# A change to a kernel

A Trainium2 kernel in raw Bass. Each change is traced through the code before it is run; then its result is given, and at the end why.

## The inputs

From the reference program:

~~~python
D_MODEL = 1024
BATCH = 1
SEQ = 256
DEPTH = 1
HEAD_DIM = 64
Q_BLOCK = 128
N_BRANCH = 4
BRANCH_WIDTH = 256
MOBA_HEADS = 4
MOBA_BLOCK = 256
MOBA_TOPK = 3
DIFF_HEADS = 4
DIFF_QK_DIM = 32
DIFF_V_DIM = 2 * DIFF_QK_DIM
SB_HEADS = 4
SWA_Q_HEADS = 4
SWA_KV_HEADS = 2
SWA_WINDOW = 128
REL_BUCKETS = 32
REL_MAX_DIST = 128
N_BIAS_HEADS = MOBA_HEADS + DIFF_HEADS + SWA_Q_HEADS
N_GROUPS = 4
EXPERTS_PER_GROUP = 8
N_EXPERTS = N_GROUPS * EXPERTS_PER_GROUP
EXPERT_TOPK = 2
D_EXPERT = 512
MOE_BLOCK = 128
NORM_EPS = 1e-6
MOBA_COLS = 3 * MOBA_HEADS * HEAD_DIM
DIFF_COLS = DIFF_HEADS * (4 * DIFF_QK_DIM + DIFF_V_DIM)
SB_COLS = 3 * SB_HEADS * HEAD_DIM
SWA_COLS = (SWA_Q_HEADS + 2 * SWA_KV_HEADS) * HEAD_DIM
IN_COLS = MOBA_COLS + DIFF_COLS + SB_COLS + SWA_COLS
kernel_name = "hybrid_gated_moba_diff_stickbreak_swa_hmoe"
_drawn_inputs = setup_inputs
def setup_inputs(seed: int = 0) -> dict:
    key = jax.random.key(seed)
    ks = jax.random.split(key, 24)
    def nrm(k, shape, scale):
        return jax.random.normal(k, shape, jnp.float32) * scale
    return {
        "x": nrm(ks[0], (BATCH, SEQ, D_MODEL), 1.0),
        "rel_bias": nrm(ks[1], (REL_BUCKETS, N_BIAS_HEADS), 0.5),
        "g_mix": 1.0 + nrm(ks[2], (DEPTH, D_MODEL), 0.02),
        "w_in": nrm(ks[3], (DEPTH, D_MODEL, IN_COLS), D_MODEL ** -0.5),
        "diff_lq1": nrm(ks[4], (DEPTH, DIFF_QK_DIM), 0.1),
        "diff_lk1": nrm(ks[5], (DEPTH, DIFF_QK_DIM), 0.1),
        "diff_lq2": nrm(ks[6], (DEPTH, DIFF_QK_DIM), 0.1),
        "diff_lk2": nrm(ks[7], (DEPTH, DIFF_QK_DIM), 0.1),
        "diff_subln": 1.0 + nrm(ks[8], (DEPTH, DIFF_V_DIM), 0.02),
        "swa_sinks": nrm(ks[9], (DEPTH, SWA_Q_HEADS), 1.0),
        "w_gate": nrm(ks[10], (DEPTH, N_BRANCH, D_MODEL, D_MODEL), D_MODEL ** -0.5),
        "w_br": nrm(ks[11], (DEPTH, N_BRANCH, BRANCH_WIDTH, D_MODEL), BRANCH_WIDTH ** -0.5),
        "w_o": nrm(ks[12], (DEPTH, D_MODEL, D_MODEL), D_MODEL ** -0.5),
        "g_ffn": 1.0 + nrm(ks[13], (DEPTH, D_MODEL), 0.02),
        "w_route_group": nrm(ks[14], (DEPTH, D_MODEL, N_GROUPS), D_MODEL ** -0.5),
        "b_route_group": nrm(ks[15], (DEPTH, N_GROUPS), 0.01),
        "w_route_expert": nrm(ks[16], (DEPTH, D_MODEL, N_EXPERTS), D_MODEL ** -0.5),
        "b_route_expert": nrm(ks[17], (DEPTH, N_EXPERTS), 0.01),
        "w1": nrm(ks[18], (DEPTH, N_EXPERTS, D_MODEL, D_EXPERT), D_MODEL ** -0.5),
        "w3": nrm(ks[19], (DEPTH, N_EXPERTS, D_MODEL, D_EXPERT), D_MODEL ** -0.5),
        "w2": nrm(ks[20], (DEPTH, N_EXPERTS, D_EXPERT, D_MODEL), D_EXPERT ** -0.5),
        "g_final": 1.0 + nrm(ks[21], (D_MODEL,), 0.02),
    }
def setup_inputs(seed=0):
    import zlib
    import numpy as np
    out = dict(_drawn_inputs(seed))
    spreads = {}
    factors = {'diff_subln': 9.782,
     'swa_sinks': 45.652,
     'b_route_group': 64.0,
     'b_route_expert': 4.767,
     'g_final': 7.523,
     'g_ffn': 3.242}
    for name, (base, spread) in spreads.items():
        noise = np.random.default_rng([zlib.crc32(name.encode()), seed]).standard_normal(out[name].shape)
        drawn = base * np.exp(spread * noise) if base else spread * noise
        out[name] = jnp.asarray(drawn.astype(out[name].dtype))
    for name, factor in factors.items():
        out[name] = (out[name] * factor).astype(out[name].dtype)
    return out
~~~

## The kernel

This version passes the check below. Parts that the changes do not touch are left out, as marked.

~~~python
from contextlib import ExitStack
import concourse.bass as bass
# ... lines 3 to 8 stand in the diff
AX = mybir.AxisListType.X
P = 128
TOK = 256
NT = TOK // P
D = 1024
KD = D // P
HD = 64
EPS = 1e-6
BANK = 512
NEG = 1.0e30
C_ID, C_GE, C_LT, C_ONE, C_SLOT, C_IOTA, C_DIAG = 0, 128, 256, 384, 512, 576, 608
C_EPS, C_UNIT, C_W = 992, 993, 994
CAP = 64
NG, EPG = 4, 8
NE = NG * EPG
DE = 512
CE = DE // P
PAIRS = NE // 2
BLOCKS = TOK // CAP
UNIT = 4096
RING, RING1 = 9, 5
FIRST = 7
PAIR_UNITS = 6
PEEL = 2
STEP = 3
LOOPS = 4
MAP = 3 * P
TILE_COLS = [(0, P), (P, MAP)]
A_, B_, C_BR, D_ = range(4)
# ... lines 38 to 53 left out
def hybrid_decoder_layer(nc, a, out):
    blocks = projection_blocks()
    ends = [max(i for i, b in enumerate(blocks) if b[0] == u) + 1 for u in range(6)]
# ... lines 57 to 61 left out
    slot_uses = [n if k < RING1 else 0 for k, n in enumerate(slot_uses)]
    where = {x: u for u, x in enumerate(stream)}
    split = [x for x in stream if x[0] != "br"]
# ... lines 65 to 71 stand in the diff
                offset = at[0]
                at[0] += (size + 31) // 32 * 32
            return nc.alloc_sbuf_tensor_at(name, list(shape), dt, offset=offset)
        sem = lambda name: ctx.enter_context(nc.semaphore(name))
# ... lines 76 to 85 stand in the diff
        gmix = place("gmix", [P, KD])
        gffn = place("gffn", [P, KD])
        sub = place("sub", [P, HD])
        sinks = place("sinks", [P, 4])
        nsink = place("nsink", [P, 4])
# ... lines 91 to 96 stand in the diff
        esink = place("esink", [P, 2, 2])
        shared = at[0]
        ring_at = 229344 - RING * UNIT * 4
        units = [place(f"unit{s}", [P, UNIT], offset=ring_at + 4 * UNIT * ((s + 2) % RING)) for s in range(RING)]
        low = [place(f"low{s}", [P, KD, BANK], F32R, offset=ring_at + 4 * UNIT * ((s + 2) % RING)) for s in range(RING1)]
        high = [place(f"high{i}", [P, KD, BANK], F32R, offset=ring_at + 4 * UNIT * (RING1 + i + 2)) for i in range(2)]
# ... lines 103 to 108 left out
        hT_lo = place("hT_lo", [P, KD, TOK], F32R)
# ... lines 110 to 114 left out
        at[0] = ring_at
        qk = place("qk", [P, 16, TOK])
        bias = place("bias", [P, 12, TOK])
# ... lines 118 to 120 left out
        at[0] = shared
        xT = place("xT", [P, KD, P])
        sg = place("sg", [P, DE])
# ... lines 124 to 130 stand in the diff
        ge = place("ge", [P, NT, NG])
        eg = place("eg", [P, NT, NG])
        cg = place("cg", [P, NT, NG])
        ohg = place("ohg", [P, NT, NG])
        em = place("em", [P, NT, NE])
# ... lines 136 to 142 stand in the diff
        most = place("most", [P, 1])
        flag = place("flag", [P, 1], I32)
        gfin = place("gfin", [P, D])
        assert at[0] <= ring_at
        dram_vec = nc.dram_tensor("dram_vec", (12, MAP), F32, kind="Internal").ap()
        ident = cst[:, C_ID:C_ID + P]
        at_or_after = cst[:, C_GE:C_GE + P]
        before = cst[:, C_LT:C_LT + P]
        ones = cst[:, C_ONE:C_ONE + P]
        slot_no = cst[:, C_SLOT:C_SLOT + CAP]
# ... lines 153 to 163 stand in the diff
            w = units[u % RING1][:].rearrange("p (k n) -> p k n", k=KD)[:, ks, :]
            hi, lo = high[xi % 2][:, ks, :], low[u % RING1][:, ks, :]
            if split[xi] != ("in", 5, 0):
                return [(w, hi, lo)]
            out = []
            for kv in range(2):
                twice = lambda ap: ap[:, :, kv * P:(kv + 1) * P].rearrange("p k (g d) -> p k g d", g=2)
                src = w[:, :, TOK + kv * HD:TOK + (kv + 1) * HD].unsqueeze(2).broadcast_to([P, 4, 2, HD])
                out.append((src, twice(hi), twice(lo)))
            return out + [(w[:, :, 384:], hi[:, :, 384:], lo[:, :, 384:])]
        def part_free(eng, xi):
            if xi >= 2:
                kind, i, n = split[xi - 2]
                if kind == "in":
                    eng.wait_ge(s["proj"], ends[i])
# ... lines 179 to 185 stand in the diff
            last.then_inc(s["high"], 1)
        def low_part(eng, ops, xi, half):
            eng.wait_ge(s["high"], 2 * xi + half + 1)
            for w, hi, lo in parts(xi, half):
                last = ops.tensor_tensor(lo, w, hi.bitcast(F32), ALU.subtract)
            last.then_inc(s["low"], 1)
# ... lines 192 to 194 left out
        main, over = moe_sems("moe"), moe_sems("over")
        s_over_unit = [sem(f"s_over_unit{i}") for i in range(PAIR_UNITS)]
        s_over_slot = sem("s_over_slot")
        def arrived(eng, unit):
            eng.wait_ge(s_unit[unit % RING1], 16 * (unit // RING1 + 1))
        def slot_of(n):
            return (n + FIRST) % RING
        def unit_value(n, i=0):
            k = slot_of(n)
            first = (k - FIRST) % RING
            return i * (16 * PAIR_UNITS * STEP // RING) + 16 * (slot_uses[k] + (n - first) // RING + 1)
        def free_of(n, i=0):
            p, r = divmod(n, PAIR_UNITS)
            p = i * STEP + p
            return ((main["A"], p + 1), (main["B"], p + 1), (main["Y"], 2 * p + 2))[r // 2]
        def expert_source(r, expert):
            w = (a["w1"], a["w3"], a["w2"])[r // 2]
            e = expert + r % 2
            rows = CE if r >= 4 else KD
            return w[0, bass.ds(e, 1)].rearrange("e (p k) n -> p (e k) n", p=P, k=rows)
        def unit_view(k, r):
            return units[k][:].rearrange("p (k n) -> p k n", k=(CE if r >= 4 else KD))
        block = ctx.enter_context(nc.Block())
        @block.sync
        def _(sp):
# ... lines 220 to 242 left out
            for u, (kind, i, n) in enumerate(stream):
# ... lines 244 to 246 left out
                if kind == "in":
                    wide = min(BANK, 2816 - BANK * i)
                    src = w_in[:, :, BANK * i:BANK * i + wide]
                    dst = dst[:].rearrange("p (k n) -> p k n", k=KD)[:, :, BANK - wide:]
                elif kind == "gate":
                    src = a["w_gate"][0, i].rearrange("(p k) n -> p k n", k=KD)[:, :, BANK * n:BANK * (n + 1)]
                    dst = dst[:].rearrange("p (k n) -> p k n", k=KD)
                elif kind == "br":
                    src = a["w_br"][0, i].rearrange("(c p) n -> p c n", p=P)
                    dst = dst[:, 0:2 * D].rearrange("p (c n) -> p c n", c=2)
# ... lines 257 to 262 stand in the diff
                    k = slot_of(n)
                    if k < RING1:
                        released(max(u for u in range(len(stream)) if u % RING1 == k))
                    elif k < FIRST:
                        sp.wait_ge(s["wo"], 4)
                    else:
                        sp.wait_ge(s["pv"], 16)
                else:
                    sp.wait_ge(*free_of(n - RING, i))
                p, r = divmod(n, PAIR_UNITS)
                sp.dma_start(unit_view(slot_of(n), r), expert_source(r, (i * STEP + p) * 2)).then_inc(s_unit[slot_of(n)], 16)
            head = 2 * PAIR_UNITS
            for n in range(head):
                load_expert_unit(n)
            span = STEP * PAIR_UNITS
# ... lines 278 to 285 stand in the diff
                sp.wait_ge(main["Y"], 2 * PAIRS)
                with sp.Fori(0, BLOCKS - 1) as b:
                    with sp.Fori(0, PAIRS) as p:
                        sp.wait_ge(over["comb"], b * PAIRS + p + 1)
# ... lines 290 to 302 stand in the diff
            pool.dma_start(bias[:], bass.AP(dram_vec.tensor, 0, [[1, P], [MAP, 12], [1, TOK]])).then_inc(s["biasT"], 16)
# ... lines 304 to 310 stand in the diff
            chain = [0]
            def link(ins):
                chain[0] += 1
                ins.then_inc(s["chain_a"], 1)
                act.wait_ge(s["chain_a"], chain[0])
            act.dma_start(gffn[:], a["g_ffn"][0].rearrange("(p k) -> p k", k=KD)).then_inc(s["wr"], 16)
            act.dma_start(wr[:, :, 0:NG], a["w_route_group"][0].rearrange("(p k) n -> p k n", k=KD)).then_inc(s["wr"], 16)
            act.dma_start(wr[:, :, NG:], a["w_route_expert"][0].rearrange("(p k) n -> p k n", k=KD)).then_inc(s["wr"], 16)
            act.dma_start(rbias[:, 0:NG], a["b_route_group"][0].partition_broadcast(P)).then_inc(s["wr"], 16)
            act.dma_start(rbias[:, NG:], a["b_route_expert"][0].partition_broadcast(P)).then_inc(s["wr"], 16)
            def root(n, src, scale, dst, done):
                act.wait_ge(s["sums"], n)
                nc.scalar.activation(dst, src, ACT.Sqrt, bias=eps, scale=scale).then_inc(done, 1)
            act.wait_ge(s["cst"], 16)
            for t in range(NT):
                root(t + 1, ss[:, t:t + 1], 1.0 / D, rs[:, t:t + 1], s["rms"])
            def block_out(i):
                unit, col, kind, to, scale = blocks[i]
                src = bank[i % 8][:, 0:TOK]
                if kind in "TK":
                    return qk[:, to, :], src, scale
# ... lines 332 to 346 stand in the diff
                for i in range(ends[u - 1] if u else 0, ends[u]):
                    if i % 2 == 0:
                        act.wait_ge(s["proj"], i + 1)
                        dst, src, scale = block_out(i)
                        nc.scalar.activation(dst, src, ACT.Copy, scale=scale).then_inc(s["projA"], 1)
# ... lines 352 to 383 left out
            for st in range(16):
# ... lines 385 to 401 left out
                nc.scalar.activation(sig[:, t, n * BANK:(n + 1) * BANK], bank[4 + st % 2][:], ACT.Tanh,
                                     scale=0.5).then_inc(s["tanh"], 1)
                if st == 7:
                    act.wait_ge(s["bsq"], 1)
                    nc.scalar.activation(lsum[:].rearrange("p a b t -> p (a b t)"), lsum[:].rearrange("p a b t -> p (a b t)"),
                                         ACT.Sqrt, bias=eps, scale=1.0 / HD).then_inc(s["brms"], 1)
            for half in range(2):
                high_part(act, 15, half)
            for j in range(4):
                act.wait_ge(s["mTps"], j + 1)
# ... lines 412 to 418 stand in the diff
            nc.scalar.activation(m[:, 6, :], m[:, 5, :], ACT.Exp).then_inc(s["e2"], 1)
            def experts(z, p, first=False):
                act.wait_ge(z["A"], p + 1)
# ... lines 422 to 439 left out
            act.wait_ge(s["flag"], 1)
            crowded = act.value_load(flag[0:1, 0:1])
            with act.If(crowded > CAP):
                with act.Fori(0, BLOCKS - 1) as b:
                    with act.Fori(0, PAIRS) as p:
                        q = b * PAIRS + p
# ... lines 446 to 453 stand in the diff
            def link(ins):
                chain[0] += 1
                ins.then_inc(s["chain_d"], 1)
                dve.wait_ge(s["chain_d"], chain[0])
            def squares(t, junk):
                nc.vector.tensor_tensor_reduce(out=junk, in0=x[:, t, :], in1=x[:, t, :], scale=1.0, scalar=0.0,
                                               op0=ALU.mult, op1=ALU.add, accum_out=ss[:, t:t + 1]).then_inc(s["sums"], 1)
            def normalise(t, n, done):
                dve.wait_ge(s["rms"], n)
                link(nc.vector.reciprocal(rs[:, t:t + 1], rs[:, t:t + 1]))
                nc.vector.tensor_scalar(hk[:, t, :, :], x[:, t, :].rearrange("p (q k) -> p k q", k=KD),
                                        rs[:, t:t + 1], None, ALU.mult).then_inc(done, 1)
            def scaled(dst, src, g, done):
                nc.vector.tensor_tensor(dst, src, g.unsqueeze(2).broadcast_to([P, 2, TOK]), ALU.mult).then_inc(done, 1)
            for t in range(NT):
                dve.wait_ge(s_x[t], 16)
                squares(t, hk[:, t].rearrange("p k q -> p (k q)"))
            for t in range(NT):
                normalise(t, t + 1, s["hk"])
# ... lines 473 to 478 stand in the diff
                    last = nc.vector.scalar_tensor_tensor(out=hT_lo[:, k, :], in0=bank[j][:, (k % 2) * TOK:(k % 2 + 1) * TOK],
# ... lines 480 to 488 stand in the diff
            link(nc.vector.tensor_scalar(nsink[:], sinks[:], -1.0, None, ALU.mult))
            dve.wait_ge(s["lame"], 1)
# ... lines 491 to 493 left out
            def block_out(i):
                unit, col, kind, to, scale = blocks[i]
                src = bank[i % 8][:, 0:TOK]
# ... lines 497 to 535 left out
            def difference(st):
# ... lines 537 to 544 left out
                for t, (c0, c1) in enumerate(TILE_COLS):
                    last = nc.vector.scalar_tensor_tensor(out=pr[:, 0, c0:c1], in0=pr[:, 0, c0:c1],
# ... lines 547 to 557 left out
                nc.vector.tensor_tensor(pr[:, 0, :], pr[:, 0, :], bank[2][:, 0:MAP], ALU.subtract).then_inc(s["dd"], 1)
# ... lines 559 to 581 left out
                nc.vector.tensor_reduce(rms, sq, AX, ALU.add).then_inc(s["bsq"], 1)
# ... lines 583 to 591 left out
                nc.vector.tensor_copy(oT[:].rearrange("p c t -> p (c t)"), bank[7][:]).then_inc(s["oTs"], 1)
# ... lines 593 to 605 left out
                    nc.vector.tensor_tensor(merged[:, t, cols], merged[:, t, cols], chunk, ALU.add).then_inc(s["mrg"], 1)
# ... lines 607 to 632 left out
            for j in range(4):
                dve.wait_ge(s["mTh"], j + 1)
                pair = slice(2 * j, 2 * j + 2)
# ... lines 636 to 661 stand in the diff
            link(V.tensor_scalar(cg[:], ge[:], 0.0, -float(NE), ALU.is_equal, ALU.mult))
            link(V.tensor_tensor(cg[:], cg[:], iota(NG), ALU.add))
            link(V.tensor_reduce(m[:, 1, :], cg[:], AX, ALU.min))
            link(V.tensor_tensor(ohg[:], cg[:], t4(m[:, 1, :]), ALU.is_equal))
            dve.wait_ge(s["e2"], 1)
# ... lines 667 to 683 left out
            V.tensor_tensor(asg[:], oh1[:], oh2[:], ALU.add).then_inc(s["asg"], 1)
            V.tensor_tensor(m[:, 5, :], m[:, 4, :], m[:, 3, :], ALU.subtract).then_inc(s["eg"], 1)
# ... lines 686 to 692 left out
            link(V.tensor_tensor(gate[:], gate[:], ce[:], ALU.add))
            dve.wait_ge(s["pos"], 1)
# ... lines 695 to 702 stand in the diff
                    dve.wait_ge(z["Pw"], p)
                V.tensor_tensor(pick[:].rearrange("p t (g s) -> p t g s", g=2),
# ... lines 705 to 707 left out
            def weighted(z, p, pair, first=False):
                dve.wait_ge(z["P"], p + 1)
# ... lines 710 to 716 stand in the diff
                for half in range(2):
                    dve.wait_ge(z["gat"], 2 * p + half + 1)
                    if not first:
                        dve.wait_ge(z["B"], p)
                    V.tensor_tensor(xT[:, 4 * half:4 * half + 4, :],
                                    bank[6 + half][:].rearrange("p (k q) -> p k q", k=4),
                                    gffn[:, 4 * half:4 * half + 4].unsqueeze(2).broadcast_to([P, 4, P]),
                                    ALU.mult).then_inc(z["xT"], 1)
# ... lines 725 to 731 left out
            def outputs(z, p, first=False):
# ... lines 733 to 737 left out
                V.tensor_copy(y[:, BANK:], bank[7][:]).then_inc(z["y1"], 1)
            def experts(p, first=False, last=False):
# ... lines 740 to 742 left out
                hidden(main, p, first)
                if not last:
# ... lines 745 to 750 stand in the diff
            with dve.Fori(0, LOOPS) as i:
                for j in range(STEP):
# ... lines 753 to 755 left out
            dve.wait_ge(s["flag"], 1)
            crowded = dve.value_load(flag[0:1, 0:1])
            with dve.If(crowded > CAP):
                with dve.Fori(0, BLOCKS - 1) as b:
                    dve.wait_ge(over["comb"], b * PAIRS + 1)
                    V.tensor_scalar(slot[:], slot[:], -float(CAP), None, ALU.add).then_inc(s_over_slot, 1)
                    with dve.Fori(0, PAIRS) as p:
                        q = b * PAIRS + p
                        dve.wait_ge(over["comb"], q + 1)
                        dve.wait_ge(s_over_slot, b + 1)
                        picks(over, q, p, first=True)
                        weighted(over, q, p, first=True)
                        gathered(over, q, first=True)
# ... lines 769 to 786 stand in the diff
            def transpose_rows(src, done):
                for j in range(4):
                    for kk in range(2):
                        for t in range(NT):
                            c = kk * TOK + t * P
                            last = nc.tensor.transpose(bank[j][:, c:c + P], src(t, 2 * j + kk), ident)
                    last.then_inc(done, 1)
            pe.wait_ge(s["small"], 16 * 10)
            mm(bank[7][0:12, 0:MAP], relb[:], onehot[:], start=True, stop=True).then_inc(s["tr1"], 1)
            pe.wait_ge(s["cst"], 16)
            pe.wait_ge(s["hk"], NT)
            transpose_rows(lambda t, k: hk[:, t, k, :], s["tr1"])
            def three(dst, a_hi, a_lo, b_hi, b_lo, first, last):
# ... lines 800 to 827 stand in the diff
            pe.wait_ge(s["projD"], nb // 2)
            def qk_rows(b, h):
                half = slice((h % 2) * HD, (h % 2) * HD + HD)
                if b == A_:
                    return [(QK["Aq"] + h // 2, QK["Ak"] + h // 2, half)]
                if b == B_:
                    rows = slice(32 * h, 32 * h + 32)
# ... lines 835 to 925 left out
            for j in range(4):
                branch(3, j)
# ... lines 928 to 961 stand in the diff
                    pe.wait_ge(z["y0"], p - 1)
                    pe.wait_ge(z["y1"], p - 1)
                for half in range(2):
# ... lines 965 to 972 stand in the diff
                for w in range(2):
                    if not first:
# ... lines 975 to 983 left out
            def turn_hidden(z, p):
# ... lines 985 to 989 left out
                for t in range(NT):
                    last = nc.tensor.transpose(bank[5][:, t * P:(t + 1) * P], pickw[:, t, :], ident)
# ... lines 992 to 1000 stand in the diff
                            last = mm(bank[6 + n][g * CAP:(g + 1) * CAP, :], hidT[:, c, g * CAP:(g + 1) * CAP],
# ... lines 1002 to 1019 stand in the diff
                if not first:
                    combine(main, p - 1, start=start)
                turn_hidden(main, p)
                if not last:
# ... lines 1024 to 1029 stand in the diff
                for j in range(STEP):
                    experts(i * STEP + PEEL + j, PEEL + j, i)
            for p in range(PEEL + LOOPS * STEP, PAIRS):
                experts(p, p, last=(p == PAIRS - 1))
# ... lines 1034 to 1046 stand in the diff
                        down(over, q, slots, here)
                        combine(over, q)
_INS = ["x", "rel_bias", "g_mix", "w_in", "diff_lq1", "diff_lk1", "diff_lq2", "diff_lk2", "diff_subln", "swa_sinks",
# ... lines 1050 to 1091 left out
~~~

## The check

Each version is built for the chip and then run in the instruction-level simulator with its race detector on. The run must end, and the outputs must be finite and agree with the reference within bounds. A version can fail by a data race, a semaphore race, a deadlock, NaN or inf, wrong values, a read of memory that it has not written, or a refusal by the build. The simulator fills memory that was never written with NaN and refuses most reads of bytes that still belong to an earlier tile. The race detector takes semaphore waits and drains, with what follows from them, as order. Queue order serves between TensorE's matmuls and transposes, except in the row-tile case below; on another engine it does not order a compute instruction's write after an earlier compute instruction's read, whatever the distance. It also counts as data races, when nothing orders them, two engines on one PSUM bank and 32-partition quadrant, reads included; two matmuls from different row tiles of one tiling mode into one bank and quadrant; and two Pool instructions in which different Q7 cores both read or both write the same 16 partitions, the cores being counted from each operand's start partition. A wait on an engine's compute instruction covers its earlier compute instructions. Most reads of SBUF or PSUM bytes last written under another tensor's name are refused, padding included.

## Change 1, to the kernel above

~~~diff
--- before.py
+++ after.py
@@ -3,6 +3,7 @@
 from concourse import mybir
 F32 = mybir.dt.float32
 F32R = mybir.dt.float32r
+BF16 = mybir.dt.bfloat16
 I32 = mybir.dt.int32
 ALU = mybir.AluOpType
 ACT = mybir.ActivationFunctionType
@@ -65,7 +66,7 @@
     with ExitStack() as ctx:
         at = [16512]
         def place(name, shape, dt=F32, offset=None):
-            size = 4
+            size = 2 if dt == BF16 else 4
             for n in shape[1:]:
                 size *= n
             if offset is None:
@@ -76,10 +77,15 @@
         bank = [ctx.enter_context(nc.psum_tensor(f"bank{i}", [P, BANK], F32)) for i in range(8)]
         cst = place("cst", [P, C_W])
         x = place("x", [P, NT, D])
+        hk_at = at[0]
         hk = place("hk", [P, NT, KD, P])
+        hk_hi = place("hk_hi", [P, NT, KD, P], F32R, offset=hk_at)
         hT_at = at[0]
         hT_hi = place("hT_hi", [P, KD, TOK], F32R)
         h2T = place("h2T", [P, KD, TOK], offset=hT_at)
+        xg = place("xg", [P, NT, D], offset=hT_at)
+        before_bf = place("before_bf", [P, P], BF16)
+        ones_bf = place("ones_bf", [P, P], BF16)
         merged = hk[:].rearrange("p t k q -> p t (k q)")
         wr = place("wr", [P, KD, NG + NE])
         rbias = place("rbias", [P, NG + NE])
@@ -91,6 +97,7 @@
         lqk = place("lqk", [P, 2, 2, 32])
         lam = place("lam", [P, 8])
         ss = place("ss", [P, 2])
+        ss4 = place("ss4", [P, 2, 2])
         rs = place("rs", [P, 2])
         nm = place("nm", [P, 2, 2, 2])
         lsum = place("lsum", [P, 2, 2, 2])
@@ -124,7 +131,8 @@
         hid = place("hid", [P, CE, P])
         hidT = place("hidT", [P, CE, P])
         y = place("y", [P, D])
-        pick = place("pick", [P, NT, P])
+        hk_lo = place("hk_lo", [P, NT, KD, P], F32R)
+        pick = place("pick", [P, NT, P], F32R)
         pickw = place("pickw", [P, NT, P])
         pickT = place("pickT", [P, NT, P])
         lg = place("lg", [P, NT, NG + NE])
@@ -136,7 +144,7 @@
         ce = place("ce", [P, NT, NE])
         oh1 = place("oh1", [P, NT, NE])
         oh2 = place("oh2", [P, NT, NE])
-        asg = place("asg", [P, NT, NE])
+        asg = place("asg", [P, NT, NE], BF16)
         gate = place("gate", [P, NT, NE])
         slot = place("slot", [P, NT, NE])
         m = place("m", [P, 10, NT])
@@ -153,11 +161,12 @@
         eps = cst[:, C_EPS:C_EPS + 1]
         unit1 = cst[:, C_UNIT:C_UNIT + 1]
         names = """cst small wr late scratch biasT hk tr1 dvec lamx lame proj projA projD scores sread norm probs maps logs
-            ptps dd pt gate tanh pv oev bsq brms ob oTps oTs br mrg mTps mTh mTl hTh hTl high low wo h2ps h2T lg_ps eg sums e2 asg
-            pos flag fx stored chain_a chain_d rms hk2"""
+            ptps dd pt gate tanh pv oev bsq brms ob oTps oTs br mrg first_half bf x1 x2 squared scaledD scaledA rs h2A h2D hkh hkl total mTps mTh mTl hTh hTl high low wo h2ps lg_ps eg sums e2 asg
+            pos flag stored chain_a chain_d rms"""
         s = {n: sem("s_" + n) for n in names.split()}
         s_x = [sem(f"s_rows{t}") for t in range(NT)]
         s_unit = [sem(f"s_unit{i}") for i in range(RING)]
+        s_last = [sem(f"s_last{i}") for i in range(2)]
         def parts(xi, half):
             u = where[split[xi]]
             ks = slice(4 * half, 4 * half + 4)
@@ -179,7 +188,10 @@
                 else:
                     eng.wait_ge(s["gate"], 4 * i + 2 * n + 2)
         def high_part(act, xi, half):
-            arrived(act, where[split[xi]])
+            if xi == 0 and half == 0:
+                act.wait_ge(s["first_half"], 16)
+            else:
+                arrived(act, where[split[xi]])
             part_free(act, xi)
             for w, hi, lo in parts(xi, half):
                 last = nc.scalar.activation(hi, w, ACT.Copy)
@@ -257,6 +269,9 @@
                 else:
                     src = w_o[:, :, BANK * i:BANK * (i + 1)]
                     dst = dst[:].rearrange("p (k n) -> p k n", k=KD)
+                if u == 0:
+                    sp.dma_start(dst[:, 0:4, :], src[:, 0:4, :]).then_inc(s["first_half"], 16)
+                    dst, src = dst[:, 4:, :], src[:, 4:, :]
                 sp.dma_start(dst, src).then_inc(s_unit[u % RING1], 16)
             def load_expert_unit(n, i=0, loop=False):
                 if n < RING and not loop:
@@ -278,8 +293,15 @@
             with sp.Fori(0, LOOPS) as i:
                 for n in range(head, head + span):
                     load_expert_unit(n, i, loop=True)
-            for n in range(head + LOOPS * span, PAIRS * PAIR_UNITS):
+            for n in range(head + LOOPS * span, PAIRS * PAIR_UNITS - 2):
                 load_expert_unit(n)
+            for half in range(2):
+                cols = slice(half * BANK, (half + 1) * BANK)
+                for n in range(PAIRS * PAIR_UNITS - 2, PAIRS * PAIR_UNITS):
+                    if half == 0:
+                        sp.wait_ge(*free_of(n - RING))
+                    src = expert_source(n % PAIR_UNITS, PAIRS * 2 - 2)
+                    sp.dma_start(unit_view(slot_of(n), 4)[:, :, cols], src[:, :, cols]).then_inc(s_last[half], 16)
             sp.wait_ge(s["flag"], 1)
             crowded = sp.value_load(flag[0:1, 0:1])
             with sp.If(crowded > CAP):
@@ -290,13 +312,15 @@
                         for r in range(PAIR_UNITS):
                             sp.dma_start(unit_view(r, r), expert_source(r, p * 2)).then_inc(s_over_unit[r], 16)
                 sp.wait_ge(over["comb"], (BLOCKS - 1) * PAIRS + 1)
-            sp.wait_ge(main["comb"], PAIRS)
             for t in range(NT):
-                sp.wait_ge(s["fx"], t + 1)
-                sp.dma_start(out[0, t * P:(t + 1) * P, :], x[:, t, :]).then_inc(s["stored"], 16)
+                sp.wait_ge((s["scaledD"], s["scaledA"])[t], 1)
+                sp.dma_start(out[0, t * P:(t + 1) * P, :], xg[:, t, :]).then_inc(s["stored"], 16)
             sp.wait_ge(s["stored"], 16 * NT)
         @block.gpsimd
         def _(pool):
+            pool.wait_ge(s["cst"], 16)
+            nc.gpsimd.tensor_copy(before_bf[:], before).then_inc(s["bf"], 1)
+            nc.gpsimd.tensor_copy(ones_bf[:], ones).then_inc(s["bf"], 1)
             pool.wait_ge(s["dvec"], 1)
             pool.dma_start(dram_vec, dvec[:]).then_inc(s["scratch"], 16)
             pool.wait_ge(s["scratch"], 16)
@@ -304,7 +328,7 @@
             for xi in (14, 15):
                 for half in range(2):
                     low_part(pool, nc.gpsimd, xi, half)
-            pool.wait_ge(s["hk2"], NT)
+            pool.wait_ge(s["wo"], 4)
             pool.dma_start(gfin[:], a["g_final"].partition_broadcast(P)).then_inc(s["late"], 16)
         @block.scalar
         def _(act):
@@ -332,15 +356,16 @@
                 if kind == "V":
                     return vv[:, to[1], V_AT[to[0]]:V_AT[to[0]] + 256], src, scale
                 return vv[:, :, V_AT[3]:V_AT[3] + P], src.rearrange("p (t n) -> p t n", t=NT), scale
+            high_part(act, 0, 0)
             for j in range(4):
                 act.wait_ge(s["tr1"], j + 2)
                 for k in (2 * j, 2 * j + 1):
                     last = nc.scalar.activation(hT_hi[:, k, :], bank[j][:, (k % 2) * TOK:(k % 2 + 1) * TOK], ACT.Copy,
                                                 scale=gmix[:, k:k + 1])
                 last.then_inc(s["hTh"], 1)
-            for xi in range(2):
-                for half in range(2):
-                    high_part(act, xi, half)
+            high_part(act, 0, 1)
+            for half in range(2):
+                high_part(act, 1, half)
             act.wait_ge(s["lamx"], 1)
             nc.scalar.activation(lam[:, 2:4], lam[:, 0:2], ACT.Exp).then_inc(s["lame"], 1)
             for u in range(6):
@@ -412,7 +437,20 @@
                 nc.scalar.activation(hT_hi[:, 2 * j:2 * j + 2, :].rearrange("p k t -> p (k t)"), bank[j][:],
                                      ACT.Copy, scale=0.5).then_inc(s["mTh"], 1)
             for t in range(NT):
-                root(NT + t + 1, ss[:, t:t + 1], 1.0 / D, rs[:, t:t + 1], s["rms"])
+                act.wait_ge(s["x1"], t + 1)
+                link(nc.scalar.activation(y[:], x[:, t, :], ACT.Square, accum_out=ss[:, t:t + 1]))
+                nc.scalar.activation(rs[:, t:t + 1], ss[:, t:t + 1], ACT.Sqrt, bias=eps, scale=1.0 / D).then_inc(s["rms"], 1)
+                act.wait_ge(s["wr"], 16 * 5)
+                for j in (1, 3):
+                    act.wait_ge(s["h2ps"], 4 * t + j + 1)
+                    for k in (2 * j, 2 * j + 1):
+                        c = (k % 2) * TOK + t * P
+                        last = nc.scalar.activation(h2T[:, k, t * P:(t + 1) * P], bank[j][:, c:c + P], ACT.Copy,
+                                                    scale=gffn[:, k:k + 1])
+                    last.then_inc(s["h2A"], 1)
+                act.wait_ge(s["rs"], t + 1)
+                nc.scalar.activation(hk_hi[:, t, :, :], x[:, t, :].rearrange("p (q k) -> p k q", k=KD), ACT.Copy,
+                                     scale=rs[:, t:t + 1]).then_inc(s["hkh"], 1)
             act.wait_ge(s["eg"], 1)
             nc.scalar.activation(eg[:], ge[:], ACT.Exp).then_inc(s["e2"], 1)
             act.wait_ge(s["eg"], 2)
@@ -446,8 +484,16 @@
                         act.wait_ge(over["comb"], q + 1)
                         experts(over, q, first=True)
                 act.wait_ge(over["comb"], (BLOCKS - 1) * PAIRS + 1)
-            for t in range(NT):
-                root(2 * NT + t + 1, ss[:, t:t + 1], 1.0 / D, rs[:, t:t + 1], s["rms"])
+            for n in range(2):
+                for t in range(NT):
+                    act.wait_ge(s["x2"], 2 * n + t + 1)
+                    cols = slice(n * BANK, (n + 1) * BANK)
+                    last = nc.scalar.activation(y[:, t * BANK:(t + 1) * BANK], x[:, t, cols], ACT.Square,
+                                                accum_out=ss4[:, t, n:n + 1])
+                    last.then_inc(s["squared"], 1)
+            root(NT + 1, ss[:], 1.0 / D, rs[:], s["rms"])
+            act.wait_ge(s["rs"], NT + 1)
+            nc.scalar.activation(xg[:, 1, :], xg[:, 1, :], ACT.Copy, scale=rs[:, 1:2]).then_inc(s["scaledA"], 1)
         @block.vector
         def _(dve):
             chain = [0]
@@ -473,6 +519,7 @@
             dve.wait_ge(s["small"], 16 * 10)
             dve.wait_ge(s["tr1"], 1)
             nc.vector.tensor_tensor(dvec[:], bank[7][0:12, 0:MAP], bmask[:], ALU.add).then_inc(s["dvec"], 1)
+            low_part(dve, nc.vector, 0, 0)
             for j in range(4):
                 dve.wait_ge(s["hTh"], j + 1)
                 for k in (2 * j, 2 * j + 1):
@@ -480,9 +527,9 @@
                                                           scalar=gmix[:, k:k + 1], in1=hT_hi[:, k, :].bitcast(F32),
                                                           op0=ALU.mult, op1=ALU.subtract)
                 last.then_inc(s["hTl"], 1)
-            for xi in range(2):
-                for half in range(2):
-                    low_part(dve, nc.vector, xi, half)
+            low_part(dve, nc.vector, 0, 1)
+            for half in range(2):
+                low_part(dve, nc.vector, 1, half)
             link(nc.vector.tensor_tensor(lqk[:, :, 0, :], lqk[:, :, 0, :], lqk[:, :, 1, :], ALU.mult))
             nc.vector.tensor_reduce(lam[:, 0:2], lqk[:, :, 0, :], AX, ALU.add).then_inc(s["lamx"], 1)
             link(nc.vector.tensor_scalar(sub[:], sub[:], 1.0 - LAM_INIT, None, ALU.mult))
@@ -636,26 +683,37 @@
                 nc.vector.scalar_tensor_tensor(out=hT_lo[:, pair, :].rearrange("p k t -> p (k t)"), in0=bank[j][:],
                                                scalar=0.5, in1=hT_hi[:, pair, :].bitcast(F32).rearrange("p k t -> p (k t)"),
                                                op0=ALU.mult, op1=ALU.subtract).then_inc(s["mTl"], 1)
+            dve.wait_ge(s["wr"], 16 * 5)
             for t in range(NT):
                 for n in range(2):
-                    dve.wait_ge(s["wo"], 2 * n + t + 1)
+                    dve.wait_ge(s["wo"], 2 * t + n + 1)
                     cols = slice(n * BANK, (n + 1) * BANK)
-                    link(nc.vector.tensor_tensor(x[:, t, cols], x[:, t, cols], bank[4 + 2 * t + n][:], ALU.add))
-                squares(t, hk[:, t].rearrange("p k q -> p (k q)"))
-            for t in range(NT):
-                normalise(t, NT + t + 1, s["hk2"])
-            dve.wait_ge(s["wr"], 16 * 5)
-            for j in range(4):
-                dve.wait_ge(s["h2ps"], j + 1)
-                scaled(h2T[:, 2 * j:2 * j + 2, :], bank[j][:].rearrange("p (k t) -> p k t", k=2),
-                       gffn[:, 2 * j:2 * j + 2], s["h2T"])
+                    last = nc.vector.tensor_tensor(x[:, t, cols], x[:, t, cols], bank[4 + 2 * t + n][:], ALU.add)
+                    if n == 0:
+                        link(last)
+                last.then_inc(s["x1"], 1)
+                for j in (0, 2):
+                    dve.wait_ge(s["h2ps"], 4 * t + j + 1)
+                    nc.vector.tensor_tensor(h2T[:, 2 * j:2 * j + 2, t * P:(t + 1) * P],
+                                            bank[j][:].rearrange("p (k t) -> p k t", k=2)[:, :, t * P:(t + 1) * P],
+                                            gffn[:, 2 * j:2 * j + 2].unsqueeze(2).broadcast_to([P, 2, P]),
+                                            ALU.mult).then_inc(s["h2D"], 1)
+                dve.wait_ge(s["rms"], NT + t + 1)
+                nc.vector.reciprocal(rs[:, t:t + 1], rs[:, t:t + 1]).then_inc(s["rs"], 1)
+                dve.wait_ge(s["rs"], t + 1)
+                dve.wait_ge(s["hkh"], t + 1)
+                nc.vector.scalar_tensor_tensor(out=hk_lo[:, t, :, :], in0=x[:, t, :].rearrange("p (q k) -> p k q", k=KD),
+                                               scalar=rs[:, t:t + 1], in1=hk_hi[:, t, :, :].bitcast(F32),
+                                               op0=ALU.mult, op1=ALU.subtract).then_inc(s["hkl"], 1)
             V = nc.vector
             t4 = lambda ap: ap.unsqueeze(2).broadcast_to([P, NT, NG])
             t32 = lambda ap: ap.unsqueeze(2).broadcast_to([P, NT, NE])
             iota = lambda n: cst[:, C_IOTA:C_IOTA + n].unsqueeze(1).broadcast_to([P, NT, n])
-            dve.wait_ge(s["lg_ps"], 1)
-            link(V.tensor_tensor(lg[:], bank[4][:, 0:NT * (NG + NE)].rearrange("p (t n) -> p t n", t=NT),
-                                 rbias[:].unsqueeze(1).broadcast_to([P, NT, NG + NE]), ALU.add))
+            R = NG + NE
+            for t in range(NT):
+                dve.wait_ge(s["lg_ps"], t + 1)
+                link(V.scalar_tensor_tensor(out=lg[:, t, :], in0=bank[4][:, t * R:(t + 1) * R], scalar=rs[:, t:t + 1],
+                                            in1=rbias[:], op0=ALU.mult, op1=ALU.add))
             link(V.tensor_reduce(m[:, 0, :], lg[:, :, 0:NG], AX, ALU.max))
             V.tensor_tensor(ge[:], lg[:, :, 0:NG], t4(m[:, 0, :]), ALU.subtract).then_inc(s["eg"], 1)
             dve.wait_ge(s["eg"], 1)
@@ -695,8 +753,6 @@
             link(V.scalar_tensor_tensor(out=slot[:], in0=bank[5][:, 0:NT * NE].rearrange("p (t e) -> p t e", t=NT),
                                         scalar=1.0, in1=asg[:], op0=ALU.add, op1=ALU.mult))
             link(V.tensor_scalar(slot[:], slot[:], -1.0, None, ALU.add))
-            link(V.tensor_reduce(most[:], bank[5][:, NT * NE:(NT + 1) * NE], AX, ALU.max))
-            V.tensor_copy(flag[:], most[:]).then_inc(s["flag"], 1)
             def picks(z, p, pair, first=False):
                 if not first:
                     dve.wait_ge(z["gat"], 2 * p)
@@ -710,7 +766,7 @@
                 if not first:
                     dve.wait_ge(z["STp"], p)
                 V.tensor_tensor(pickw[:].rearrange("p t (g s) -> p t g s", g=2),
-                                pick[:].rearrange("p t (g s) -> p t g s", g=2),
+                                pick[:].bitcast(F32).rearrange("p t (g s) -> p t g s", g=2),
                                 gate[:, :, bass.ds(2 * pair, 2)].unsqueeze(3).broadcast_to([P, NT, 2, CAP]),
                                 ALU.mult).then_inc(z["Pw"], 1)
             def gathered(z, p, first=False):
@@ -745,6 +801,8 @@
                     gathered(main, p + 1)
                 outputs(main, p, first)
             picks(main, 0, 0, first=True)
+            link(V.tensor_reduce(most[:], bank[5][:, NT * NE:(NT + 1) * NE], AX, ALU.max))
+            V.tensor_copy(flag[:], most[:]).then_inc(s["flag"], 1)
             gathered(main, 0, first=True)
             experts(0, first=True)
             experts(1)
@@ -769,18 +827,22 @@
                         hidden(over, q, first=True)
                         outputs(over, q, first=True)
                 dve.wait_ge(over["comb"], (BLOCKS - 1) * PAIRS + 1)
-            dve.wait_ge(main["comb"], PAIRS)
-            for t in range(NT):
-                for n in range(2):
+            dve.wait_ge(s["late"], 16)
+            for n in range(2):
+                for t in range(NT):
                     cols = slice(n * BANK, (n + 1) * BANK)
-                    link(V.tensor_tensor(x[:, t, cols], x[:, t, cols], bank[2 * t + n][:], ALU.add))
-                squares(t, hk[:, t].rearrange("p k q -> p (k q)"))
-            dve.wait_ge(s["late"], 16)
-            for t in range(NT):
-                dve.wait_ge(s["rms"], 2 * NT + t + 1)
-                link(V.reciprocal(rs[:, t:t + 1], rs[:, t:t + 1]))
-                V.scalar_tensor_tensor(out=x[:, t, :], in0=x[:, t, :], scalar=rs[:, t:t + 1], in1=gfin[:],
-                                       op0=ALU.mult, op1=ALU.mult).then_inc(s["fx"], 1)
+                    dve.wait_ge(s["total"], 2 * n + t + 1)
+                    V.tensor_tensor(x[:, t, cols], x[:, t, cols], bank[2 * t + n][:], ALU.add).then_inc(s["x2"], 1)
+                    dve.wait_ge(s["x2"], 2 * n + t + 1)
+                    last = V.tensor_tensor(xg[:, t, cols], x[:, t, cols], gfin[:, cols], ALU.mult)
+                    if n == 1:
+                        link(last)
+            dve.wait_ge(s["squared"], 4)
+            V.tensor_tensor(ss[:], ss4[:, :, 0], ss4[:, :, 1], ALU.add).then_inc(s["sums"], 1)
+            dve.wait_ge(s["rms"], 2 * NT + 1)
+            V.reciprocal(rs[:], rs[:]).then_inc(s["rs"], 1)
+            dve.wait_ge(s["rs"], NT + 1)
+            V.tensor_scalar(xg[:, 0, :], xg[:, 0, :], rs[:, 0:1], None, ALU.mult).then_inc(s["scaledD"], 1)
         @block.tensor
         def _(pe):
             mm = nc.tensor.matmul
@@ -800,28 +862,35 @@
                 mm(dst, a_hi, b_hi, start=first, stop=False)
                 mm(dst, a_hi, b_lo, start=False, stop=False)
                 return mm(dst, a_lo, b_hi, start=False, stop=last)
-            pe.wait_ge(s["hTl"], 4)
             pe.wait_ge(s["dvec"], 1)
-            for i, (u, col, kind, to, scale) in enumerate(blocks):
+            def project(i, t, ks):
+                u, col, kind, to, scale = blocks[i]
                 hi, lo = high[u % 2], low[u % RING1]
+                dst = bank[i % 8]
+                for k in ks:
+                    pe.wait_ge(s["hTl"], k // 2 + 1)
+                    pe.wait_ge(s["low"], 2 * u + k // 4 + 1)
+                    go = (k == 0, k == KD - 1)
+                    if kind == "T":
+                        c = slice(col, col + P)
+                        last = three(dst[:, 0:TOK], hi[:, k, c], lo[:, k, c], hT_hi[:, k, :], hT_lo[:, k, :], *go)
+                    else:
+                        rows = slice(t * P, (t + 1) * P)
+                        to_cols = rows if kind == "W" else slice(0, TOK)
+                        c = slice(col, col + (P if kind == "W" else TOK))
+                        last = three(dst[:, to_cols], hT_hi[:, k, rows], hT_lo[:, k, rows], hi[:, k, c], lo[:, k, c], *go)
+                return last
+            for half in range(2):
+                for i in range(ends[0]):
+                    last = project(i, None, range(4 * half, 4 * half + 4))
+                    if half:
+                        last.then_inc(s["proj"], 1)
+            for i in range(ends[0], len(blocks)):
+                kind, to = blocks[i][2:4]
                 if i >= 8:
                     pe.wait_ge((s["projA"], s["projD"])[i % 2], (i - 8) // 2 + 1)
-                dst = bank[i % 8]
-                tiles = range(NT) if kind == "W" else [to[1] if kind == "V" else None]
-                for t in tiles:
-                    for k in range(KD):
-                        pe.wait_ge(s["low"], 2 * u + k // 4 + 1)
-                        go = (k == 0, k == KD - 1)
-                        if kind == "T":
-                            c = slice(col, col + P)
-                            last = three(dst[:, 0:TOK], hi[:, k, c], lo[:, k, c], hT_hi[:, k, :], hT_lo[:, k, :], *go)
-                        else:
-                            rows = slice(t * P, (t + 1) * P)
-                            wide = P if kind == "W" else TOK
-                            to_cols = slice(t * P, (t + 1) * P) if kind == "W" else slice(0, TOK)
-                            c = slice(col, col + wide)
-                            last = three(dst[:, to_cols], hT_hi[:, k, rows], hT_lo[:, k, rows], hi[:, k, c], lo[:, k, c],
-                                         *go)
+                for t in range(NT) if kind == "W" else [to[1] if kind == "V" else None]:
+                    last = project(i, t, range(KD))
                 last.then_inc(s["proj"], 1)
             nb = len(blocks)
             pe.wait_ge(s["projA"], (nb + 1) // 2)
@@ -928,34 +997,48 @@
             pe.wait_ge(s["mrg"], 16)
             transpose_rows(lambda t, k: merged[:, t, :].rearrange("p (q k) -> p k q", k=KD)[:, k, :], s["mTps"])
             pe.wait_ge(s["tanh"], 16)
-            for n in range(2):
+            def out_product(t, n):
                 xi = split.index(("wo", n, 0))
                 hi, lo = high[xi % 2], low[where[split[xi]] % RING1]
-                for t in range(NT):
-                    rows = slice(t * P, (t + 1) * P)
-                    for k in range(KD):
-                        pe.wait_ge(s["mTl"], k // 2 + 1)
-                        pe.wait_ge(s["low"], 2 * xi + k // 4 + 1)
-                        last = three(bank[4 + 2 * t + n][:], hT_hi[:, k, rows], hT_lo[:, k, rows], hi[:, k, :], lo[:, k, :],
-                                     k == 0, k == KD - 1)
-                    last.then_inc(s["wo"], 1)
-            pe.wait_ge(s["hk2"], NT)
-            transpose_rows(lambda t, k: hk[:, t, k, :], s["h2ps"])
-            pe.wait_ge(s["h2T"], 4)
-            pe.wait_ge(s["wr"], 16 * 5)
-            R = NG + NE
-            for t in range(NT):
+                rows = slice(t * P, (t + 1) * P)
+                for k in range(KD):
+                    pe.wait_ge(s["mTl"], k // 2 + 1)
+                    pe.wait_ge(s["low"], 2 * xi + k // 4 + 1)
+                    last = three(bank[4 + 2 * t + n][:], hT_hi[:, k, rows], hT_lo[:, k, rows], hi[:, k, :], lo[:, k, :],
+                                 k == 0, k == KD - 1)
+                last.then_inc(s["wo"], 1)
+            def turn_rows(t):
+                pe.wait_ge(s["x1"], t + 1)
+                rows = x[:, t, :].rearrange("p (q k) -> p k q", k=KD)
+                for j in range(4):
+                    for kk in range(2):
+                        c = kk * TOK + t * P
+                        last = nc.tensor.transpose(bank[j][:, c:c + P], rows[:, 2 * j + kk, :], ident)
+                    last.then_inc(s["h2ps"], 1)
+            def route(t):
+                R = NG + NE
+                pe.wait_ge(s["h2D"], 2 * t + 2)
+                pe.wait_ge(s["h2A"], 2 * t + 2)
                 for k in range(KD):
                     last = mm(bank[4][:, t * R:(t + 1) * R], h2T[:, k, t * P:(t + 1) * P], wr[:, k, :],
                               start=(k == 0), stop=(k == KD - 1))
-            last.then_inc(s["lg_ps"], 1)
+                last.then_inc(s["lg_ps"], 1)
+            out_product(0, 0)
+            out_product(0, 1)
+            out_product(1, 0)
+            turn_rows(0)
+            out_product(1, 1)
+            route(0)
+            turn_rows(1)
+            route(1)
             pe.wait_ge(s["asg"], 1)
-            mm(bank[5][:, 0:NE], before, asg[:, 0, :], start=True, stop=True)
-            mm(bank[5][:, NE:2 * NE], ones, asg[:, 0, :], start=True, stop=False)
-            mm(bank[5][:, NE:2 * NE], before, asg[:, 1, :], start=False, stop=True)
-            mm(bank[5][:, 2 * NE:3 * NE], ones, asg[:, 0, :], start=True, stop=False)
-            mm(bank[5][:, 2 * NE:3 * NE], ones, asg[:, 1, :], start=False, stop=True).then_inc(s["pos"], 1)
-            pe.wait_ge(s["flag"], 1)
+            pe.wait_ge(s["bf"], 2)
+            mm(bank[5][:, 0:NE], before_bf[:], asg[:, 0, :], start=True, stop=True)
+            mm(bank[5][:, NE:2 * NE], ones_bf[:], asg[:, 0, :], start=True, stop=False)
+            mm(bank[5][:, NE:2 * NE], before_bf[:], asg[:, 1, :], start=False, stop=True)
+            mm(bank[5][:, 2 * NE:3 * NE], ones_bf[:], asg[:, 0, :], start=True, stop=False)
+            mm(bank[5][:, 2 * NE:3 * NE], ones_bf[:], asg[:, 1, :], start=False, stop=True).then_inc(s["pos"], 1)
+            pe.wait_ge(s["hkl"], NT)
             def gather(z, p, first=False):
                 pe.wait_ge(z["P"], p + 1)
                 if not first:
@@ -965,8 +1048,9 @@
                     for k in range(4 * half, 4 * half + 4):
                         c = (k % 4) * P
                         for t in range(NT):
-                            last = mm(bank[6 + half][:, c:c + P], hk[:, t, k, :], pick[:, t, :],
-                                      start=(t == 0), stop=(t == NT - 1))
+                            mm(bank[6 + half][:, c:c + P], hk_hi[:, t, k, :], pick[:, t, :], start=(t == 0), stop=False)
+                            last = mm(bank[6 + half][:, c:c + P], hk_lo[:, t, k, :], pick[:, t, :], start=False,
+                                      stop=(t == NT - 1))
                     last.then_inc(z["gat"], 1)
             def up(z, p, slots, here, first=False):
                 pe.wait_ge(z["xT"], 2 * p + 2)
@@ -992,9 +1076,8 @@
                 last.then_inc(z["STp"], 1)
             def down(z, p, slots, here):
                 pe.wait_ge(z["hT"], p + 1)
-                for g in range(2):
-                    here(4 + g)
                 for n in range(2):
+                    here(4 + n)
                     for c in range(CE):
                         for g in range(2):
                             rhs = units[slots[4 + g]][:].rearrange("p (c n) -> p c n", c=CE)
@@ -1002,18 +1085,27 @@
                                       rhs[:, c, n * BANK:(n + 1) * BANK], start=(c == 0), stop=(c == CE - 1))
                     last.then_inc(z["Y"], 1)
             def combine(z, p, start=False, stop=False):
-                pe.wait_ge(z["y0"], p + 1)
-                pe.wait_ge(z["y1"], p + 1)
                 pe.wait_ge(z["ST"], p + 1)
-                for t in range(NT):
-                    for n in range(2):
+                for n in range(2):
+                    pe.wait_ge((z["y0"], z["y1"])[n], p + 1)
+                    for t in range(NT):
                         last = mm(bank[2 * t + n][:], pickT[:, t, :], y[:, n * BANK:(n + 1) * BANK],
                                   start=start, stop=stop, skip_group_check=True)
-                last.then_inc(z["comb"], 1)
+                        if stop:
+                            last.then_inc(s["total"], 1)
+                if not stop:
+                    last.then_inc(z["comb"], 1)
             def experts(p, base, i=0, first=False, last=False, start=False):
                 n0 = base * PAIR_UNITS
                 slots = [slot_of(n0 + r) for r in range(PAIR_UNITS)]
-                here = lambda r: pe.wait_ge(s_unit[slots[r]], unit_value(n0 + r, i))
+                def here(r):
+                    if r < 4:
+                        pe.wait_ge(s_unit[slots[r]], unit_value(n0 + r, i))
+                    elif last:
+                        pe.wait_ge(s_last[r - 4], 32)
+                    elif r == 4:
+                        for q in (4, 5):
+                            pe.wait_ge(s_unit[slots[q]], unit_value(n0 + q, i))
                 up(main, p, slots, here, first)
                 if not last:
                     gather(main, p + 1, first=first)
@@ -1024,6 +1116,7 @@
                     pe.wait_ge(main["xT"], 2 * p + 4)
                 down(main, p, slots, here)
             gather(main, 0, first=True)
+            pe.wait_ge(s["flag"], 1)
             experts(0, 0, first=True)
             experts(1, 1, start=True)
             with pe.Fori(0, LOOPS) as i:
@@ -1034,13 +1127,15 @@
             combine(main, PAIRS - 1, stop=True)
             crowded = pe.value_load(flag[0:1, 0:1])
             with pe.If(crowded > CAP):
-                pe.wait_ge(main["comb"], PAIRS)
+                pe.wait_ge(s["total"], 4)
                 pe.nop().then_inc(over["comb"], 1)
                 with pe.Fori(0, BLOCKS - 1) as b:
                     with pe.Fori(0, PAIRS) as p:
                         q = b * PAIRS + p
                         slots = list(range(PAIR_UNITS))
-                        here = lambda r: pe.wait_ge(s_over_unit[r], 16 * q + 16)
+                        def here(r):
+                            for w in (r,) if r < 4 else (4, 5):
+                                pe.wait_ge(s_over_unit[w], 16 * q + 16)
                         gather(over, q, first=True)
                         up(over, q, slots, here, first=True)
                         turn_hidden(over, q)
~~~

### Trace

1. The hunks, in diff order.
- `BF16` and `place` sizing: 2 bytes for that dtype.
- Buffers: `hk_hi` over `hk`; `xg` over `hT_hi`; `before_bf`, `ones_bf`, `ss4` and `hk_lo` new; `pick` becomes F32R and `asg` BF16.
- Semaphores: `fx`, `hk2` and `h2T` go; `first_half`, `bf`, `x1`, `x2`, `squared`, `scaledD`/`scaledA`, `rs`, `h2A`/`h2D`, `hkh`/`hkl`, `total` and `s_last` come.
- `high_part` and SP: the first unit arrives in two halves. The last two expert units arrive by column halves. The stores read `xg`.
- Pool: two bf16 copies; `gfin` now waits `wo` 4.
- ACT: part (0,0) before the `hT_hi` loop; squares, half of `h2T`, and `hk_hi`; final squares and scaling.
- DVE: `low_part(0,0)` before `hT_lo`; per-tile residual, `h2T` and `hk_lo`; `lg` per tile; `flag` later; final stage rewritten.
- PE: `hTl` 4 becomes a wait per k, with unit 0 projected by halves; the output product and routing are interleaved (banks 0-7); position matmuls use bf16; gather uses high and low parts; down and combine run by column halves.

2. Space. Does the growth still meet `assert at[0] <= ring_at`? `ring_at` is 229344 - 147456 = 81888. From 16512: `cst` 4000, `x` 8192, `hk` 8192 and `hT_hi` 8192 give 45088. The bf16 pair adds 512, `wr` 1152 and `rbias` 160, giving 46912. The small tensors through `esink` add 1120, so `shared` is 48032. From there `xT` 4096, `sg` 2048, `hid` and `hidT` 4096, `y` 4096, `hk_lo` 8192 and three picks 3072 give 73632. `lg` 288, the four group tensors 128, `em` 256, `ce`/`oh1`/`oh2` 768, `asg` 128, `gate`/`slot` 512, `m` 96, `most`/`flag` 64 and `gfin` 4096 give 79968. It fits with 1920 bytes over.

3. Position matmuls. `before_bf` and `ones_bf` are written by Pool after `cst` 16, and PE waits `bf` 2. The values are 0 and 1, exact in bf16. `asg` is written as BF16 under its own name. SBUF operands on Pool are legal. Closed by `pe.wait_ge(s["bf"], 2)`.

4. First projection. PE previously held at `pe.wait_ge(s["hTl"], 4)` before writing any projection bank. `transpose_rows` puts the transposed rows into banks 0 to 3. ACT reads `bank[j]` and increments `hTh`; DVE then reads `bank[j]` again and increments `hTl`.
The new loop calls `project(i, None, range(4 * half, ...))` with `dst = bank[i % 8]`. Passing `None` as t leaves only kind T legal here, since the other arm computes `t * P`. `projection_blocks` is left out, but `unit 0` is 512 columns and a T block is P wide. Columns 0 to 511 are the MOBA q and k columns, so four blocks in banks 0 to 3 is the natural count.

5. Trips by hand for half 0, where `low` needs only 1 for k < 4.
- i=0: k=0 waits `hTl` 1 and writes bank 0, which DVE has left. k=2 waits `hTl` 2.
- i=1: `hTl` 2 is already known, so bank 1 is free.
- i=2: k=0 asks for `hTl` 1 and writes bank 2. The largest value asked for in this half is 3 // 2 + 1 = 2. The bank 2 reads for j=2 end only at `hTl` 3.
- i=3: the same for bank 3, which needs `hTl` 4.
Can `low` 1 supply the order? `low_part(dve, nc.vector, 0, 0)` stands before the `hT_lo` loop, and `high_part(act, 0, 0)` stands before the `hT_hi` loop, so it cannot. The `low` 2 that would follow those reads is awaited only in half 1. The `dvec` wait is earlier still. PE may overwrite bank 2 with a start matmul while ACT or DVE still reads, or has yet to read, the transposed rows. This is an unordered overwrite and a same-bank access of two engines, which the Trainium skill's PSUM page calls a collision that the hardware does not arbitrate.

6. Output stage. `h2T` lies over `hT_hi`, and DVE may write tile 0 of it after `h2ps` 1 while `out_product(1, 1)` still reads `hT_hi`. The write covers columns 0:128 of each k and the read covers 128:256. The tile 0 products were issued before `turn_rows(0)`, and the Trainium skill's TensorE page has matmuls complete in program order. Closed by `rows = slice(t * P, (t + 1) * P)`.

7. Where do `hT_lo` and the temporaries of the left-out lines sit against `y` and `hk_lo`? `y` is written at `x1` 1, while `out_product(1, ...)` may still read `hT_lo`. The offset before `hT_lo` is left out, so this stays open.

8. Banks 0 to 3 between tiles: `turn_rows(1)` follows `route(0)`, which waits `h2D` 2 and `h2A` 2, so all four tile 0 reads are over. That closes.

9. Bank 4 in routing. `route(t)` writes `bank[4][:, t * R:(t + 1) * R]`, columns 0:36 and then 36:72. DVE now runs `dve.wait_ge(s["lg_ps"], t + 1)` and reads tile 0 at `lg_ps` 1. Does anything order that read against `route(1)`? Before it, DVE waits `h2ps` up to 7, `rms` 4, `rs` 2 and `hkh` 2. These come from the turns and from ACT, none from `route(1)`. `route(1)` waits `h2D` 4 and `h2A` 4, which DVE and ACT post before the `lg` read. So the bank 4 read and the `route(1)` matmuls are unordered on one bank and the same quadrants. The columns are disjoint, but the PSUM page counts disjoint columns as a collision, and so does the check. The old single `lg_ps` increment after both tiles prevented it.

10. Expert stage. `most` reads bank 5 after `picks`, and PE waits `flag` before `experts(0)`; gather 0 uses only banks 6 and 7. For the last pair, each `s_last[half]` receives 2 x 16 = 32, matching the wait of 32, and its slots were freed by `free_of(n - RING)`. Closed.

11. Final stage. `total` rises four times in the order n, t, matching `2 * n + t + 1`; each bank `2 * t + n` is read after its own last matmul. `squared` 4 precedes the `ss` sum, and `root(NT + 1)` meets `sums` 3. ACT's use of `xg[:, 1]` follows `rs` 3, later than the linked DVE writes. Closed.

12. Weighing. Space, counts and operand legality show no refusal or deadlock. Two PSUM orderings were lost: banks 2 and 3 in the first half projection, met first, and bank 4 between `route(1)` and the tile 0 logits. The second rests wholly on printed lines; the first needs only that unit 0 has more than two blocks. A detector that goes by semaphore order should report a data race, most likely at the first projection.

Verdict before the run: it fails with a data race (chance of passing: 4 in 100).

### Result

The version failed with a data race.

~~~text
PsumBankConflict: PSUM bank conflict (core 0): PE WRITE(bank2) and the earlier Activation READ(bank2) both use PSUM bank 2, partitions 0-31, and nothing orders them: the earlier instruction is Activation instruction #14 and engine PE is only synchronized with Activation instructions through #12.
Prior Instruction I-423 : ACT Activation out=[dt.float32r@hT_hi_53_set+1280:[[2048, 128], [1, 256]]] in=[dt.float32@bank2_set+256:[[512, 128], [1, 256]], 0, dt.float32@gmix_60_set+5:[[8, 128], [1, 1]], 0] func=ActivationFunctionType.Copy  update:S[s_hTh]++1
Current Instruction I-1783 :  PE Matmult wait:S[s_low]>=1 out=[dt.float32@bank2_set:[[512, 128], [1, 256]]] in=[dt.float32r@hT_hi_53_set:[[2048, 128], [1, 256]], dt.float32r@high0_87_set+256:[[4096, 128], [1, 128]]] start_tensor_calc=True stop_tensor_calc=False tile_size=(128, 128) tile_position=(0, 0) 
~~~

## Trying a fix

Step 5 found this: matmul I-1783 enters bank 2 knowing Activation only through #12, while #14 (I-423) reads it. Each block must wait `hTl` i + 1. Mended too: step 9's bank 4, step 7's `y`, `y` overwritten under unfinished combines, and likely `wo` release counts.

~~~diff
--- before.py
+++ after.py
@@ -278,5 +278,8 @@
                     k = slot_of(n)
                     if k < RING1:
-                        released(max(u for u in range(len(stream)) if u % RING1 == k))
+                        u = max(u for u in range(len(stream)) if u % RING1 == k)
+                        released(u)
+                        if stream[u][0] == "wo":
+                            sp.wait_ge(s["wo"], 3 + stream[u][1])
                     elif k < FIRST:
                         sp.wait_ge(s["wo"], 4)
@@ -439,5 +442,5 @@
             for t in range(NT):
                 act.wait_ge(s["x1"], t + 1)
-                link(nc.scalar.activation(y[:], x[:, t, :], ACT.Square, accum_out=ss[:, t:t + 1]))
+                link(nc.scalar.activation(merged[:, t, :], x[:, t, :], ACT.Square, accum_out=ss[:, t:t + 1]))
                 nc.scalar.activation(rs[:, t:t + 1], ss[:, t:t + 1], ACT.Sqrt, bias=eps, scale=1.0 / D).then_inc(s["rms"], 1)
                 act.wait_ge(s["wr"], 16 * 5)
@@ -489,5 +492,5 @@
                     act.wait_ge(s["x2"], 2 * n + t + 1)
                     cols = slice(n * BANK, (n + 1) * BANK)
-                    last = nc.scalar.activation(y[:, t * BANK:(t + 1) * BANK], x[:, t, cols], ACT.Square,
+                    last = nc.scalar.activation(merged[:, t, cols], x[:, t, cols], ACT.Square,
                                                 accum_out=ss4[:, t, n:n + 1])
                     last.then_inc(s["squared"], 1)
@@ -713,5 +716,5 @@
             for t in range(NT):
                 dve.wait_ge(s["lg_ps"], t + 1)
-                link(V.scalar_tensor_tensor(out=lg[:, t, :], in0=bank[4][:, t * R:(t + 1) * R], scalar=rs[:, t:t + 1],
+                link(V.scalar_tensor_tensor(out=lg[:, t, :], in0=bank[4 + t][:, t * R:(t + 1) * R], scalar=rs[:, t:t + 1],
                                             in1=rbias[:], op0=ALU.mult, op1=ALU.add))
             link(V.tensor_reduce(m[:, 0, :], lg[:, :, 0:NG], AX, ALU.max))
@@ -883,4 +886,5 @@
             for half in range(2):
                 for i in range(ends[0]):
+                    pe.wait_ge(s["hTl"], min(i + 1, 4))
                     last = project(i, None, range(4 * half, 4 * half + 4))
                     if half:
@@ -1021,5 +1025,5 @@
                 pe.wait_ge(s["h2A"], 2 * t + 2)
                 for k in range(KD):
-                    last = mm(bank[4][:, t * R:(t + 1) * R], h2T[:, k, t * P:(t + 1) * P], wr[:, k, :],
+                    last = mm(bank[4 + t][:, t * R:(t + 1) * R], h2T[:, k, t * P:(t + 1) * P], wr[:, k, :],
                               start=(k == 0), stop=(k == KD - 1))
                 last.then_inc(s["lg_ps"], 1)
~~~

`hTl` i + 1 follows both reads of bank i. Bank 5 is free for the second tile's logits, and `asg` orders the position matmuls after them. `merged` is dead at both squarings, and `wo` 3 or 4 follows each unit's last product. No wait depends on a later PE step, so no deadlock appears. The open risk is `hk_lo` lying over `hT_lo`, whose offset is left out, while the last output product runs. Chance of passing: 62 in 100.

The patched version passed the check.

The run confirms that the patched version, not run on a chip, passes; no hunk was tested alone. The `hTl` wait cures the reported fault and keeps the projection by halves. "likely `wo` release counts" guesses at left-out `released`; its waits may add order. "Mended too: [...] step 7's `y`" also rests on a left-out line: step 7 left that overlap open, so `merged` there avoids a doubt, not a shown fault.

## Why change 1 failed

The deciding rule is the Trainium skill's PSUM page: two engines on one bank and 32-partition quadrant need an order, whatever the columns. Before the change, `pe.wait_ge(s["hTl"], 4)` stood ahead of every projection and covered the reads of all four banks. The results on a chip could be wrong (not run): besides wrong reads and an error from the collision, a start matmul can overwrite rows not yet read.

The trace in hindsight. Step 5 decided it: "The largest value asked for in this half is 3 // 2 + 1 = 2". Step 4's block count was inferred, since `projection_blocks` is left out; the message confirms a block in bank 2.

False: step 11, "Closed." It never tests `y`. At `x2` 1, ACT squares into `y[:, 0:512]`, but only `total` 1 is implied, and the t = 1, n = 0 combine may still be reading those columns. The patched version writes `merged` there.

Step 9's second fault is real by the printed lines and was likely masked by the first; the patched version puts tile 1's logits in bank 5. That step's "These come from the turns and from ACT" is false of `rs`, which DVE posts itself; the finding stands. Step 7's doubt over `y` and `hT_lo` is not tested by the patched version, which no longer squares into `y` there. It still writes `hk_lo` at the same point and passes, which settles that half for the simulator only.

To carry over. When one full wait is split into waits per input slice, recheck what else it protected: each write of an output bank must still be ordered after the last reader of its old contents, by its own wait or by one that already covers it. Do the same for scratch outputs once a completion wait is split per matmul.
